# Row-tiled down-projection of the first FFN: two K=64 halves in separate PSUM banks, with the matching evacuation and handover to the qkv phase

A Trainium2 kernel in raw Bass, reviewed for correctness before it was run.

## The reference

~~~python
import jax
import jax.numpy as jnp
from jax import lax
import numpy as np
import jax, jax.numpy as jnp
D_MODEL = 2048
BATCH = 1
SEQ = 256
DEPTH = 1
D_MIX = D_MODEL
D_RWKV = D_MIX // 2
RWKV_HEAD = 64
RWKV_HEADS = D_RWKV // RWKV_HEAD
D_POOL = D_MIX - D_RWKV
POOL_WINDOWS = (2, 4, 8, 16)
N_POOL_GROUPS = len(POOL_WINDOWS)
POOL_GROUP = D_POOL // N_POOL_GROUPS
DECAY_LORA = max(32, int(round(1.8 * D_RWKV ** 0.5 / 32)) * 32)
AAA_LORA = max(32, int(round(1.8 * D_RWKV ** 0.5 / 32)) * 32)
GATE_LORA = max(32, int(round(0.6 * D_RWKV ** 0.8 / 32)) * 32)
RWKV_SPLITS = (D_RWKV, 2 * D_RWKV, 3 * D_RWKV, 3 * D_RWKV + DECAY_LORA, 3 * D_RWKV + DECAY_LORA + AAA_LORA)
N_RWKV_COLS = 3 * D_RWKV + DECAY_LORA + AAA_LORA + GATE_LORA
D_IN = N_RWKV_COLS + D_POOL
D_FF = ((8 * D_MODEL // 3 + 255) // 256) * 256
CONV_WIDTH = 3
N_MOD = 6
RMS_EPS = 1e-6
GN_EPS = 64e-5
L2_EPS = 1e-12
def _rmsnorm(x, g):
    xf = x.astype(jnp.float32)
    y = xf * lax.rsqrt(jnp.mean(xf * xf, axis=-1, keepdims=True) + RMS_EPS)
    return (y * g.astype(jnp.float32)).astype(x.dtype)
def _token_shift(z):
    return jnp.pad(z, ((0, 0), (1, 0), (0, 0)))[:, :-1]
def _wkv7_scan(r, w, k, v, a, b):
    B, T, H, N = r.shape
    def step(S, inp):
        r_t, w_t, k_t, v_t, a_t, b_t = inp
        sa = jnp.einsum('bhvk,bhk->bhv', S, a_t)
        S = S * w_t[:, :, None, :] + sa[..., None] * b_t[:, :, None, :] + v_t[..., None] * k_t[:, :, None, :]
        y = jnp.einsum('bhvk,bhk->bhv', S, r_t)
        return S, y
    xs = (jnp.moveaxis(r, 1, 0), jnp.moveaxis(w, 1, 0), jnp.moveaxis(k, 1, 0),
          jnp.moveaxis(v, 1, 0), jnp.moveaxis(a, 1, 0), jnp.moveaxis(b, 1, 0))
    S0 = jnp.zeros((B, H, N, N), jnp.float32)
    _, ys = lax.scan(step, S0, xs)
    return jnp.moveaxis(ys, 0, 1)
def _rwkv7_mixer(p, mu, w0, w2, a0, a2, g2, k_k, k_a, r_k, ln_w, ln_b):
    B, T, _ = p.shape
    f32 = jnp.float32
    p = p + mu * (_token_shift(p) - p)
    r, k, v, xw, xa, xg = jnp.split(p, list(RWKV_SPLITS), axis=-1)
    w = -jax.nn.softplus(-(w0 + jnp.tanh(xw) @ w2)) - 0.5
    a = jax.nn.sigmoid(a0 + xa @ a2)
    g = jax.nn.sigmoid(xg) @ g2
    def heads(z):
        return z.reshape(B, T, RWKV_HEADS, RWKV_HEAD)
    kk = heads(k * k_k).astype(f32)
    kk = kk / jnp.maximum(jnp.sqrt(jnp.sum(kk * kk, axis=-1, keepdims=True)), L2_EPS)
    k = k * (1.0 + (a - 1.0) * k_a)
    r_h, k_h, v_h, a_h = heads(r), heads(k), heads(v), heads(a)
    decay = jnp.exp(-jnp.exp(heads(w).astype(f32)))
    y = _wkv7_scan(r_h.astype(f32), decay, k_h.astype(f32), v_h.astype(f32),
                   -kk, kk * a_h.astype(f32))
    mean = jnp.mean(y, axis=-1, keepdims=True)
    var = jnp.mean(jnp.square(y - mean), axis=-1, keepdims=True)
    y = ((y - mean) * lax.rsqrt(var + GN_EPS)).reshape(B, T, D_RWKV)
    y = (y * ln_w.astype(f32) + ln_b.astype(f32)).astype(p.dtype)
    bonus = jnp.sum(r_h * k_h * r_k, axis=-1, keepdims=True) * v_h
    return (y + bonus.reshape(B, T, D_RWKV)) * g
def _pool_mixer(u, pool_w, pool_b, pool_scale):
    B, T, _ = u.shape
    uf = u.astype(jnp.float32).reshape(B, T, N_POOL_GROUPS, POOL_GROUP)
    cs = jnp.cumsum(uf, axis=1)
    pos = jnp.arange(1, T + 1, dtype=jnp.float32)
    outs = []
    for gi, win in enumerate(POOL_WINDOWS):
        c_g = cs[:, :, gi]
        lag = jnp.pad(c_g, ((0, 0), (win, 0), (0, 0)))[:, :T]
        mean = (c_g - lag) / jnp.minimum(pos, win)[None, :, None]
        outs.append(mean - uf[:, :, gi])
    z = jnp.stack(outs, axis=2).astype(u.dtype)
    z = jnp.einsum('btgc,gcd->btgd', z, pool_w) + pool_b
    return z.reshape(B, T, D_POOL) * pool_scale
def _conv_ffn(h, w_up, conv_w, conv_b, w_down):
    T = h.shape[1]
    u = h @ w_up
    up = jnp.pad(u, ((0, 0), (CONV_WIDTH - 1, 0), (0, 0)))
    y = conv_b
    for j in range(CONV_WIDTH):
        y = y + conv_w[j] * up[:, j:j + T]
    val, gate = jnp.split(y, 2, axis=-1)
    return (jax.nn.silu(gate) * val) @ w_down
def first_inputs(seed: int = 0) -> dict:
    key = jax.random.key(seed)
    ks = jax.random.split(key, 27)
    L = DEPTH
    def nrm(k, shape, scale):
        return jax.random.normal(k, shape, jnp.float32) * scale
    ratio = jnp.arange(D_RWKV, dtype=jnp.float32) / (D_RWKV - 1)
    w0 = (-7.0 + 5.0 * ratio ** 0.85 + 0.5)[None, :] + nrm(ks[5], (L, D_RWKV), 0.1)
    return {
        'x': nrm(ks[0], (BATCH, SEQ, D_MODEL), 1.0),
        'c': nrm(ks[1], (BATCH, D_MODEL), 1.0),
        'w_ada': nrm(ks[2], (L, D_MODEL, N_MOD * D_MODEL), D_MODEL ** -0.5),
        'b_ada': nrm(ks[3], (L, N_MOD * D_MODEL), 0.01),
        'norm1_g': 1.0 + nrm(ks[4], (L, D_MODEL), 0.05),
        'w_in': nrm(ks[6], (L, D_MODEL, D_IN), D_MODEL ** -0.5),
        'mu_shift': jax.random.uniform(ks[7], (L, N_RWKV_COLS), jnp.float32),
        'w0': w0,
        'w2': nrm(ks[8], (L, DECAY_LORA, D_RWKV), 0.5 * DECAY_LORA ** -0.5),
        'a0': nrm(ks[9], (L, D_RWKV), 0.1),
        'a2': nrm(ks[10], (L, AAA_LORA, D_RWKV), AAA_LORA ** -0.5),
        'g2': nrm(ks[11], (L, GATE_LORA, D_RWKV), GATE_LORA ** -0.5),
        'k_k': 0.85 + nrm(ks[12], (L, D_RWKV), 0.05),
        'k_a': 1.0 + nrm(ks[13], (L, D_RWKV), 0.05),
        'r_k': nrm(ks[14], (L, RWKV_HEADS, RWKV_HEAD), 0.1),
        'ln_x_w': 1.0 + nrm(ks[15], (L, D_RWKV), 0.05),
        'ln_x_b': nrm(ks[16], (L, D_RWKV), 0.01),
        'pool_w': nrm(ks[17], (L, N_POOL_GROUPS, POOL_GROUP, POOL_GROUP), POOL_GROUP ** -0.5),
        'pool_b': nrm(ks[18], (L, N_POOL_GROUPS, POOL_GROUP), 0.01),
        'pool_scale': 1.0 + nrm(ks[19], (L, D_POOL), 0.05),
        'w_out': nrm(ks[20], (L, D_MIX, D_MODEL), D_MIX ** -0.5),
        'norm2_g': 1.0 + nrm(ks[21], (L, D_MODEL), 0.05),
        'w_up': nrm(ks[22], (L, D_MODEL, 2 * D_FF), D_MODEL ** -0.5),
        'conv_w': nrm(ks[23], (L, CONV_WIDTH, 2 * D_FF), CONV_WIDTH ** -0.5),
        'conv_b': nrm(ks[24], (L, 2 * D_FF), 0.01),
        'w_down': nrm(ks[25], (L, D_FF, D_MODEL), D_FF ** -0.5),
        'norm_f_g': 1.0 + nrm(ks[26], (D_MODEL,), 0.05),
    }
def first_block(x, c, w_ada, b_ada, norm1_g, w_in, mu_shift, w0, w2, a0, a2, g2,
              k_k, k_a, r_k, ln_x_w, ln_x_b, pool_w, pool_b, pool_scale, w_out,
              norm2_g, w_up, conv_w, conv_b, w_down, norm_f_g):
    c_act = jax.nn.silu(c)
    for l in range(DEPTH):
        mod = c_act @ w_ada[l] + b_ada[l]
        sh1, sc1, gt1, sh2, sc2, gt2 = jnp.split(mod[:, None, :], N_MOD, axis=-1)
        h = _rmsnorm(x, norm1_g[l]) * (1.0 + sc1) + sh1
        p = h @ w_in[l]
        y_rwkv = _rwkv7_mixer(p[..., :N_RWKV_COLS], mu_shift[l], w0[l], w2[l], a0[l], a2[l],
                              g2[l], k_k[l], k_a[l], r_k[l], ln_x_w[l], ln_x_b[l])
        y_pool = _pool_mixer(p[..., N_RWKV_COLS:], pool_w[l], pool_b[l], pool_scale[l])
        mix = jnp.concatenate([y_rwkv, y_pool], axis=-1) @ w_out[l]
        x = x + gt1 * mix
        h = _rmsnorm(x, norm2_g[l]) * (1.0 + sc2) + sh2
        x = x + gt2 * _conv_ffn(h, w_up[l], conv_w[l], conv_b[l], w_down[l])
    return _rmsnorm(x, norm_f_g)
D_CONV = D_MODEL // 2
N_HEADS = 16
N_KV_HEADS = 4
HEAD_DIM = 64
D_ATTN = N_HEADS * HEAD_DIM
D_KV = N_KV_HEADS * HEAD_DIM
WINDOW = 128
BLOCK = 128
ROPE_THETA = 10000.0
N_BRANCH = 2
D_FF_2 = 5632
EPS = 1e-6
SPLIT_SIZES = (D_CONV, D_CONV, D_CONV, D_ATTN, D_KV, D_KV, D_MODEL, D_MODEL)
SPLIT_POINTS = tuple(int(p) for p in np.cumsum(SPLIT_SIZES)[:-1])
D_IN_PROJ = int(sum(SPLIT_SIZES))
def rmsnorm(x, g):
    xf = x.astype(jnp.float32)
    y = xf * lax.rsqrt(jnp.mean(xf * xf, axis=-1, keepdims=True) + EPS)
    return (y * g.astype(jnp.float32)).astype(x.dtype)
def centred_dwconv3(x, w):
    xp = jnp.pad(x, ((0, 0), (1, 1), (0, 0)))
    return xp[:, :-2] * w[0] + xp[:, 1:-1] * w[1] + xp[:, 2:] * w[2]
def rope(x, seq_len):
    half = HEAD_DIM // 2
    inv_freq = ROPE_THETA ** (-jnp.arange(0, half, dtype=jnp.float32) / half)
    ang = jnp.arange(seq_len, dtype=jnp.float32)[:, None] * inv_freq[None, :]
    cos = jnp.cos(ang)[None, :, None, :]
    sin = jnp.sin(ang)[None, :, None, :]
    xf = x.astype(jnp.float32)
    x1, x2 = xf[..., :half], xf[..., half:]
    out = jnp.concatenate([x1 * cos - x2 * sin, x2 * cos + x1 * sin], axis=-1)
    return out.astype(x.dtype)
def banded_window_attention(q, k, v, sink):
    b, s = q.shape[0], q.shape[1]
    nb = s // BLOCK
    grp = N_HEADS // N_KV_HEADS
    qb = q.reshape(b, nb, BLOCK, N_KV_HEADS, grp, HEAD_DIM)
    pad = ((0, 0), (BLOCK, BLOCK), (0, 0), (0, 0))
    kp = jnp.pad(k, pad).reshape(b, nb + 2, BLOCK, N_KV_HEADS, HEAD_DIM)
    vp = jnp.pad(v, pad).reshape(b, nb + 2, BLOCK, N_KV_HEADS, HEAD_DIM)
    kb = jnp.concatenate([kp[:, :-2], kp[:, 1:-1], kp[:, 2:]], axis=2)
    vb = jnp.concatenate([vp[:, :-2], vp[:, 1:-1], vp[:, 2:]], axis=2)
    scale = HEAD_DIM ** -0.5
    scores = jnp.einsum('bnqkgd,bnskd->bnkgqs', qb, kb).astype(jnp.float32) * scale
    blk = jnp.arange(nb)[:, None, None]
    qpos = blk * BLOCK + jnp.arange(BLOCK)[None, :, None]
    kpos = (blk - 1) * BLOCK + jnp.arange(3 * BLOCK)[None, None, :]
    mask = (jnp.abs(kpos - qpos) <= WINDOW) & (kpos >= 0) & (kpos < s)
    scores = jnp.where(mask[None, :, None, None], scores, -jnp.inf)
    sk = sink.astype(jnp.float32).reshape(1, 1, N_KV_HEADS, grp, 1)
    m = jnp.maximum(jnp.max(scores, axis=-1), sk)
    p = jnp.exp(scores - m[..., None])
    denom = jnp.sum(p, axis=-1) + jnp.exp(sk - m)
    p = (p / denom[..., None]).astype(v.dtype)
    out = jnp.einsum('bnkgqs,bnskd->bnqkgd', p, vb)
    return out.reshape(b, s, N_HEADS, HEAD_DIM)
def second_inputs(seed: int = 0) -> dict:
    key = jax.random.key(seed)
    ks = jax.random.split(key, 16)
    f32 = jnp.float32
    def nrm(k, shape, fan_in):
        return jax.random.normal(k, shape, f32) * (fan_in ** -0.5)
    x = jax.random.normal(ks[0], (BATCH, SEQ, D_MODEL), f32)
    return {
        "x": x,
        "norm_mix_g": 1.0 + 0.02 * jax.random.normal(ks[1], (DEPTH, D_MODEL), f32),
        "w_in": nrm(ks[2], (DEPTH, D_MODEL, D_IN_PROJ), D_MODEL),
        "b_gate": 0.02 * jax.random.normal(ks[3], (DEPTH, N_BRANCH * D_MODEL), f32),
        "conv_a_w": nrm(ks[4], (DEPTH, CONV_WIDTH, D_CONV), CONV_WIDTH),
        "w_out_a": nrm(ks[5], (DEPTH, D_CONV, D_MODEL), D_CONV),
        "sink_logits": 0.5 * jax.random.normal(ks[6], (DEPTH, N_HEADS), f32),
        "w_o_attn": nrm(ks[7], (DEPTH, D_ATTN, D_MODEL), D_ATTN),
        "w_mix_out": nrm(ks[8], (DEPTH, D_MODEL, D_MODEL), D_MODEL),
        "norm_ffn_g": 1.0 + 0.02 * jax.random.normal(ks[9], (DEPTH, D_MODEL), f32),
        "ffn_w_up": nrm(ks[10], (DEPTH, D_MODEL, 2 * D_FF_2), D_MODEL),
        "ffn_conv_w": nrm(ks[11], (DEPTH, CONV_WIDTH, 2 * D_FF_2), CONV_WIDTH),
        "ffn_conv_b": 0.02 * jax.random.normal(ks[12], (DEPTH, 2 * D_FF_2), f32),
        "ffn_w_down": nrm(ks[13], (DEPTH, D_FF_2, D_MODEL), D_FF_2),
        "norm_final_g": 1.0 + 0.02 * jax.random.normal(ks[14], (D_MODEL,), f32),
    }
def second_block(x, norm_mix_g, w_in, b_gate, conv_a_w, w_out_a, sink_logits, w_o_attn,
              w_mix_out, norm_ffn_g, ffn_w_up, ffn_conv_w, ffn_conv_b, ffn_w_down,
              norm_final_g):
    b, s, _ = x.shape
    h = x
    for l in range(DEPTH):
        u = rmsnorm(h, norm_mix_g[l])
        z = u @ w_in[l]
        b_a, c_a, v_a, q, k, v, gl_a, gl_b = jnp.split(z, SPLIT_POINTS, axis=-1)
        y_a = (b_a * centred_dwconv3(c_a * v_a, conv_a_w[l])) @ w_out_a[l]
        q = rope(q.reshape(b, s, N_HEADS, HEAD_DIM), s)
        k = rope(k.reshape(b, s, N_KV_HEADS, HEAD_DIM), s)
        v = v.reshape(b, s, N_KV_HEADS, HEAD_DIM)
        att = banded_window_attention(q, k, v, sink_logits[l])
        y_b = att.reshape(b, s, D_ATTN) @ w_o_attn[l]
        g_a = jax.nn.sigmoid(gl_a + b_gate[l, :D_MODEL])
        g_b = jax.nn.sigmoid(gl_b + b_gate[l, D_MODEL:])
        h = h + (g_a * y_a + g_b * y_b) @ w_mix_out[l]
        u2 = rmsnorm(h, norm_ffn_g[l])
        up = centred_dwconv3(u2 @ ffn_w_up[l], ffn_conv_w[l]) + ffn_conv_b[l]
        a, gv = up[..., :D_FF_2], up[..., D_FF_2:]
        h = h + (jax.nn.silu(a) * gv) @ ffn_w_down[l]
    return rmsnorm(h, norm_final_g)
def setup_inputs(seed=0):
    out = dict(first_inputs(seed))
    for name, value in second_inputs(seed + 1).items():
        if name != "x":
            out[name + "_2"] = value
    return out
def reference(
    x, c, w_ada, b_ada, norm1_g, w_in, mu_shift, w0, w2, a0, a2, g2, k_k, k_a, r_k, ln_x_w,
    ln_x_b, pool_w, pool_b, pool_scale, w_out, norm2_g, w_up, conv_w, conv_b, w_down, norm_f_g,
    norm_mix_g_2, w_in_2, b_gate_2, conv_a_w_2, w_out_a_2, sink_logits_2, w_o_attn_2,
    w_mix_out_2, norm_ffn_g_2, ffn_w_up_2, ffn_conv_w_2, ffn_conv_b_2, ffn_w_down_2,
    norm_final_g_2,
):
    x = first_block(
        x, c, w_ada, b_ada, norm1_g, w_in, mu_shift, w0, w2, a0, a2, g2, k_k, k_a, r_k, ln_x_w,
        ln_x_b, pool_w, pool_b, pool_scale, w_out, norm2_g, w_up, conv_w, conv_b, w_down,
        norm_f_g,
    )
    return second_block(
        x, norm_mix_g_2, w_in_2, b_gate_2, conv_a_w_2, w_out_a_2, sink_logits_2, w_o_attn_2,
        w_mix_out_2, norm_ffn_g_2, ffn_w_up_2, ffn_conv_w_2, ffn_conv_b_2, ffn_w_down_2,
        norm_final_g_2,
    )
_drawn_inputs = setup_inputs
def setup_inputs(seed=0):
    import zlib
    import numpy as np
    out = dict(_drawn_inputs(seed))
    spreads = {}
    factors = {'a0': 3.887,
     'ln_x_w': 3.633,
     'ln_x_b': 8.0,
     'pool_b': 8.0,
     'conv_b': 7.147,
     'norm_mix_g_2': 2.962,
     'b_gate_2': 8.0,
     'sink_logits_2': 64.0,
     'norm_ffn_g_2': 14.03,
     'ffn_conv_b_2': 13.757,
     'norm_final_g_2': 7.875}
    for name, (base, spread) in spreads.items():
        noise = np.random.default_rng([zlib.crc32(name.encode()), seed]).standard_normal(out[name].shape)
        drawn = base * np.exp(spread * noise) if base else spread * noise
        out[name] = jnp.asarray(drawn.astype(out[name].dtype))
    for name, factor in factors.items():
        out[name] = (out[name] * factor).astype(out[name].dtype)
    return out
~~~

## The kernel before

This version passed the check below.

Parts that the change does not touch are left out, as marked.

~~~python
from contextlib import ExitStack
import concourse.bass as bass
from concourse import mybir
ALU = mybir.AluOpType
ACT = mybir.ActivationFunctionType
AX = mybir.AxisListType
F32 = mybir.dt.float32
F32R = mybir.dt.float32r
P = 128
T = 256
DM = 2048
KT = DM // P
HEAD = 64
DR = DM // 2
NR = DR // P
DFF = 5632
NF = DFF // P
NPOOL = 4
GATE = 160
LORA = 64
CH = 64
CHUNK = 2048
HALF = CHUNK // 2
RING = 4
DKT = 15
NGROUP = 4
NQ = 16
NKV = 4
RMS_EPS = 1e-6
GN_EPS = 64e-5
L2_EPS = 1e-12
EXP_HALF = 0.6065306597126334
MASKED = -1.0e30
ADA0 = 2 * KT
LORA_CHUNKS = 3
SEGMENTS = 5
SEG_HALVES = 12
PHASES = [("pool", 8), ("lora", 3), ("wkv", 24), ("woutp", 8), ("wout", 8), ("up1", 88), ("down1", 48), ("qkv", 12), ("cvb", 24),
          ("gates", 32), ("ao", 16), ("mix", 16), ("up2", 88), ("down2", 48)]
FIRST_CHUNK = {}
# ... lines 41 to 44 left out
N_WEIGHT_CHUNKS = _n
POOL_ADA = {n: 2 if n in (10, 12) else 1 for n in range(14)}
OPEN_ADA = {6: 2, 8: 2, 10: 2}
SEGMENT_ADA = 14
PE_VECTORS = 5
LATE = 5
LATE_FIRST, LATE_END = 2, 2 + KT
# ... lines 52 to 73 left out
ORDER = raw_order()
N_RING = len(ORDER)
N_RAW = 6 * KT + N_WEIGHT_CHUNKS
PLACE = [r for r, (what, _) in enumerate(ORDER) if what == "w"]
ADA_PLACE = [r for r, (what, _) in enumerate(ORDER) if what == "ada"]
LAST_ADA = ADA_PLACE[-1]
VECTORS = (1, 0, 2, 3, 4, 5)
# ... lines 81 to 88 left out
RAW = [6 * KT + raw_place(at) for at in range(N_WEIGHT_CHUNKS)]
# ... lines 90 to 98 left out
TILES = {"pool": 8, "lora": 3, "wkv": 24, "woutp": 16, "wout": 16, "up1": 88, "down1": 16, "qkv": 12, "cvb": 24, "gates": 32, "ao": 32,
         "mix": 16, "up2": 88, "down2": 16}
FIRST_TILE = {}
# ... lines 102 to 105 left out
HALVES = {"pool": 2, "lora": 2, "wkv": 2, "up1": 2, "qkv": 2, "cvb": 2, "gates": 2, "ao": 1, "up2": 2}
PARAMS = [("c", KT), ("b_ada", 6 * KT), ("norm1_g", KT), ("mu", 27), ("w0", NR), ("a0", NR), ("k_k", NR), ("k_a", NR),
# ... lines 108 to 111 left out
PCOL = {}
# ... lines 113 to 116 left out
N_PARAM = _n
C_RES = {"ident": 0, "ones": 128, "headones": 256, "eps": 384, "rms_eps": 384, "gn_eps": 385}
N_CRES = 386
C_WKV = {"prod": 0, "level": 256, "eye": 640, "scan": 704}
N_CWKV = 960
C_ATT = {"cos": 0, "sin": 256, "rot": 512, "band": 640}
N_CATT = 1152
SCRATCH = 2048
LORA_AT = {3: (0, 1), 4: (2,), 5: (3,)}
OPEN_FIRST = 2
OPEN_PREPARATION = {4: (1, 4), 7: (7,), 8: (8,), 9: (9,), 10: (10, 14)}
HALF_STEPS = (0, 1, 3, 4, 5, 7, 8, 9, 11, 12, 13, 15)
# ... lines 129 to 153 left out
PAIRS = {0: ((0, 1), (2, 3)), 1: ((0, 2), (1, 3))}
LAST_WKV = FIRST_CHUNK["wkv"] + SEG_HALVES // 2 * (SEGMENTS - 1) - 1
# ... lines 156 to 159 left out
FOUR_ORDER = {"pool": range(KT), "lora": range(KT), "wout": range(NR), "up1": range(KT), "qkv": range(KT), "up2": range(KT)}
def blocks_program(nc, stream, x_in, param_in, lora_in, pool_w_in, pool_inv_in, res_in, wkv_in, att_in, out):
    with ExitStack() as ctx:
        def sb(name, shape, dt=F32):
            return ctx.enter_context(nc.sbuf_tensor(name, shape, dt))
        def sem(name):
            return ctx.enter_context(nc.semaphore(name))
# ... lines 167 to 271 left out
        bank = [ctx.enter_context(nc.psum_tensor(f"bank{n}", [P, 512], F32)) for n in range(4)]
        banks4 = ctx.enter_context(nc.psum_tensor("banks4", [P, 4, 512], F32))
# ... lines 274 to 310 left out
        pool_z, pool_mm, pool_out = sem("pool_z"), sem("pool_mm"), sem("pool_out")
        rot_mm, roped, vt_mm, vt_ready = sem("rot_mm"), sem("roped"), sem("vt_mm"), sem("vt_ready")
        score_mm, masked, shifted, expd, divided = sem("score_mm"), sem("masked"), sem("shifted"), sem("expd"), sem("divided")
        av_mm, av_ready = sem("av_mm"), sem("av_ready")
        kk_half, kk_raw, normed_y, convolved = sem("kk_half"), sem("kk_raw"), sem("normed_y"), sem("convolved")
        yahi_ready, ya_ready, merged, small_out = sem("yahi_ready"), sem("ya_ready"), sem("merged"), sem("small_out")
        pt_mm, pt_ready, o_mm, oahi_ready, oa_ready = sem("pt_mm"), sem("pt_ready"), sem("o_mm"), sem("oahi_ready"), sem("oa_ready")
        def tile_bank(t):
            if isinstance(t, tuple):
                return bank[4 + t[1]][:, :]
            for phase in ("up1", "up2"):
                n = t - FIRST_TILE[phase]
                if 0 <= n < TILES[phase]:
                    return bank[(0, 1, 4, 5)[n % 4]][:, :]
            n = t - FIRST_TILE["woutp"]
            if 0 <= n < TILES["woutp"]:
                return bank[(1, 3, 0)[n % 3]][:, :]
            n = t - FIRST_TILE["wout"]
            if 0 <= n < TILES["wout"]:
                return bank[4 + n % 4][:, :]
            n = t - FIRST_TILE["ao"]
            if 0 <= n < TILES["ao"] and n % 4 < 2:
                return bank[(3, 7)[n % 4]][:, :]
            return bank[t % 2][:, :]
        def large_half(t):
            return tile_bank(t)[:, 0:T]
        def small_half(t):
            return tile_bank(t)[:, T:2 * T]
        def pcol(name, n, count=1):
            return par[:, bass.ds(PCOL[name] + n, count)] if not isinstance(n, int) else par[:, PCOL[name] + n:PCOL[name] + n + count]
        def one(t, n):
            if isinstance(n, int):
                return t[:, n]
            return t[:, bass.ds(n, 1)].rearrange("p o n -> p (o n)")
        def col(t, n):
            return t[:, n:n + 1] if isinstance(n, int) else t[:, bass.ds(n, 1)]
        def flat(t):
            return t.rearrange("p a b -> p (a b)")
        def half(e):
            return slice(64 * e, 64 * e + 64)
        def level_out(level):
            return banks4[:, 0:2, 0:256].rearrange("p b (s x) -> p b s x" if level % 2 else "p b (s x) -> p s b x", s=2)
        def by_head(t):
            return t.rearrange("p a (b n) -> p (a b) n", n=HEAD)
        def four_pairs(t):
            return t[:].rearrange("p (a b m) t -> p a b (m t)", a=2, b=2)
        def kept(t, n):
            return t[:, n:n + 2] if isinstance(n, int) else t[:, bass.ds(n, 2)]
        FILLS = ["h0", "h1", "mixed", "h2", "u1", "gmix", "u2"]
        SUMS = ["x0", "x1", "x2", "x4", "x5"]
        READ_BEFORE = {"mixed": 2 * FIRST_CHUNK["woutp"], "h2": 2 * FIRST_CHUNK["up1"]}
        def make_chain(eng, counter):
            now = {"n": 0, "i": 0, "per": 0, "due": 0}
            def link(ins):
                now["n"] += 1
                ins.then_inc(counter, 1)
                eng.wait_ge(counter, now["n"] + now["per"] * now["i"])
            def enter(i, start, per):
                now["due"] = now["n"] + per
                now["n"] -= per * start
# ... lines 371 to 380 left out
        def _(sp):
# ... lines 382 to 391 left out
            def freed(r):
                what, n = ORDER[r]
                if what == "w":
                    sp.wait_ge(lo_ready, 2 * n + 2)
                else:
                    sp.wait_ge(ada_used, n + 1)
# ... lines 398 to 442 left out
            for phase, end in zip(later, ends):
# ... lines 444 to 448 left out
                def period(i):
                    for q in range(RING):
                        sp.wait_ge(lo_ready, 2 * (c0 + q) + 2 + 2 * RING * i)
                        load((looped + q, i, RING))
                if phase == "up1":
# ... lines 454 to 466 left out
        def _(pe):
            def product(k, i, dh, t, blocks, pair, starts, stops, ready=None):
                pe.wait_ge(lo_ready, k + 1 + dh * i)
                mm = blocks_product(k, t, blocks, pair, starts, stops, ready)
                mm.then_inc(half_used, 1)
            def blocks_product(k, t, blocks, pair, starts, stops, ready=None):
                for n, (b, kt) in enumerate(blocks):
                    if ready is not None:
                        pe.wait_ge(a_ready, ready + kt + 1)
                    wh, wl = whi[:, k % RING, b], wlo[:, k % RING, b]
                    last = n == len(blocks) - 1
                    nc.tensor.matmul(tile_bank(t), wh, flat(pair[:, kt]), start=starts and n == 0, stop=False)
                    mm = nc.tensor.matmul(small_half(t), wl, pair[:, kt, 0], start=False, stop=stops and last)
                return mm
            def tile_wait(t, i, dt, banks=2):
                if t >= 2:
                    pe.wait_ge(tile_sum, t + 1 - banks + dt * i)
            def full_half(phase, n, i, per_iter, fill=None, free=False):
                k = 2 * FIRST_CHUNK[phase] + n
                t = FIRST_TILE[phase] + n // 2
                if n % 2 == 0 and not free:
                    tile_wait(t, i, per_iter, 4 if phase in ("up1", "up2") else 2)
                ready = 16 * FILLS.index(fill) if fill is not None and n < 2 else None
                product(k, i, 2 * per_iter, t, [(b, 8 * (n % 2) + b) for b in range(8)], gated2 if phase == "mix" else act2,
                        n % 2 == 0, n % 2 == 1, ready)
            def first_four(phase, fill, norm=None, behind=None, filled=0):
                order = FOUR_ORDER[phase]
                f = FILLS.index(fill)
                for half in range(len(order) // 2):
                    if norm is not None and half == 2:
                        stat(norm)
                    if norm is not None and half == 4:
                        spread_norm(norm)
                    k = 2 * FIRST_CHUNK[phase] + half
                    pe.wait_ge(lo_ready, k + 1)
                    for n in range(4 * (half // 2), 4 * (half // 2) + 4):
                        if half % 2 == 0:
                            pe.wait_ge(a_ready, 16 * f + filled + n + 1)
                        for j in range(2):
                            mm = blocks_product(k, (phase, 2 * (half % 2) + j), [(4 * j + n % 4, order[n])], act2,
                                                n == 0, n == len(order) - 1)
                    mm.then_inc(half_used, 1)
                    if behind is not None:
                        behind(half)
            def ada_chunk(n):
                r, kt = ADA_PLACE[n], n % KT
                pe.wait_ge(raw_full[r % RING], 16 * (r // RING + 1))
                if kt == 0 and n // KT:
                    pe.wait_ge(ada_copied, n // KT)
                src = raw[:, r % RING].rearrange("p k n -> p (k n)")
                for g in range(4):
                    mm = nc.tensor.matmul(ada[32 * g:32 * g + 32, :], crep[:, kt], src[:, 512 * g:512 * g + 512],
                                          start=kt == 0, stop=kt == KT - 1, tile_position=(0, 32 * g))
                mm.then_inc(ada_used, 1)
            def ada_turn(n):
                pe.wait_ge(ada_copied, n + 1)
                for b in range(4):
                    mm = nc.tensor.transpose(aux[:, b * P:(b + 1) * P], ada_row[:, b * P:(b + 1) * P], ident)
                mm.then_inc(ada_turned, 1)
            def ada_late():
# ... lines 527 to 572 left out
            for n in range(8, 16):
                full_half("pool", n, 0, 0, free=n < 12)
                behind_pool(n)
                if n == 14:
                    pe.wait_ge(mod_ready, 1)
                    ada_turn(1)
            pe.wait_ge(tile_sum, FIRST_TILE["pool"] + 4)
            first_four("lora", "h1")
            def lora_decay(j):
# ... lines 582 to 806 left out
            def quarter(s, q):
                h = wkv_half(s, q // 2)
                k = 2 * FIRST_CHUNK["wkv"] + h
                if s == SEGMENTS - 1:
# ... lines 811 to 813 left out
                    if q == 0:
                        pe.wait_ge(tile_sum, t - 1)
                    if q == 2:
                        pe.wait_ge(ada_copied, PE_VECTORS)
                    if q % 2 == 0:
                        tile_wait(t, 0, 0, 3)
                        pe.wait_ge(lo_ready, k + 1)
                    blocks = [(b, NR + b) for b in range(4 * (q % 2), 4 * (q % 2) + 4)]
                    mm = blocks_product(k, t, blocks, act2, q % 2 == 0, q % 2 == 1)
                    if q % 2 == 1:
                        mm.then_inc(half_used, 1)
                    return
                t = FIRST_TILE["wkv"] + h // 2
                if h % 2 == 0 and q % 2 == 0:
                    tile_wait(t, 0, 0)
                if q % 2 == 0:
                    pe.wait_ge(lo_ready, k + 1)
                blocks = [(b, 8 * rows_half(k) + b) for b in range(4 * (q % 2), 4 * (q % 2) + 4)]
                mm = blocks_product(k, t, blocks, act2, q % 4 == 0, q % 4 == 3)
                if q % 2 == 1:
                    mm.then_inc(half_used, 1)
            def pool_step(j):
                pe.wait_ge(pool_z, j + 1)
# ... lines 837 to 844 left out
            def opening():
                pe.wait_ge(tile_sum, FIRST_TILE["lora"])
                chunks = iter(range(ADA0, ADA0 + KT))
                for n in range(OPEN_FIRST, SEG_HALVES):
                    full_half("wkv", n, 0, 0, free=n < OPEN_FIRST + 4)
                    for j in LORA_AT.get(n, ()):
                        if j == 0:
                            pe.wait_ge(lora_loaded, 16)
                            pe.wait_ge(lora_act, 1)
                            pe.wait_ge(tile_sum, FIRST_TILE["lora"] + 4)
                        lora_decay(j)
                    if n == 6:
# ... lines 857 to 878 left out
                            next(steps)
                        for q in quarters(s, n, part):
                            quarter(s, q)
                        if part == 1 and n % 2 == 0 and n < SEGMENT_ADA and not last:
                            for a in (n, n + 1):
                                ada_chunk(ADA0 + sum(OPEN_ADA.values()) + SEGMENT_ADA * (s - 1) + a)
                        if not last:
                            next(steps)
                        if n == 10 and part == 0 and not last:
                            kk_spread(s)
                    if n == 2 and s > 1:
                        pe.wait_ge(bonus_added, s)
                        ada_turn(s)
                    if n == 7 and not last:
                        kk_step(s)
                    if n == 15 and not last:
                        bonus_step(s)
            opening()
            for s in range(1, SEGMENTS):
                segment(s)
            def loop(phase, body, times, fill, first=0):
                with pe.Fori(first, times) as i:
                    for n in range(2 * body):
                        full_half(phase, n, i, body, fill)
            def down(phase, which):
                def body(i):
                    for j in range(4):
                        t = FIRST_TILE[phase] + j
                        tile_wait(t, i, 4)
                        for c in range(3):
                            if j == 0:
                                pe.wait_ge(ff_ready, which * NF + min(DKT * c + DKT, NF))
                            k0 = 2 * (FIRST_CHUNK[phase] + 3 * j + c)
                            n = min(NF - DKT * c, DKT)
                            product(k0, i, 24, t, [(b, DKT * c + b) for b in range(8)], ff2, c == 0, False)
                            product(k0 + 1, i, 24, t, [(b - 8, DKT * c + b) for b in range(8, n)], ff2,
                                    False, c == 2)
                with pe.Fori(0, 4) as i:
                    body(i)
            pe.wait_ge(y_ready, NGROUP)
            first_four("wout", "mixed", filled=NR)
            for n in range(4, TILES["wout"]):
                t = FIRST_TILE["wout"] + n
                tile_wait(t, 0, 0, 4)
                product(2 * FIRST_CHUNK["wout"] + n, 0, 0, t, [(b, b) for b in range(NR)], act2, True, True)
            stat("x1")
            spread_norm("x1")
            first_four("up1", "h2")
            for n in range(8):
                full_half("up1", n, 1, 4, free=n < 4)
            loop("up1", 4, LATE_END, None, LATE_FIRST)
            ada_late()
            loop("up1", 4, 22, None, LATE_END)
            ada_turn(LATE)
            down("down1", 0)
            first_four("qkv", "u1", "x2")
            for n in range(8, 24):
                full_half("qkv", n, 0, 0, free=n < 12)
            def branches(i):
                for n in range(24):
                    full_half("cvb", n, i, 12)
            branches(0)
            pe.wait_ge(att_loaded, 16)
            pe.wait_ge(tile_sum, FIRST_TILE["cvb"])
            for p in range(2):
                mm = nc.tensor.matmul(work[0][:, p * T:(p + 1) * T], rot, qkv[:, 8 + p], start=True, stop=True)
            mm.then_inc(rot_mm, 1)
            for s in range(2):
                for p in range(2):
                    mm = nc.tensor.transpose(work[1][:, s * 256 + p * P:s * 256 + (p + 1) * P],
                                             qkv[:, 10 + p, s * P:(s + 1) * P], ident)
            mm.then_inc(vt_mm, 1)
            branches(1)
            def attend(n, i, kv):
                j = 4 * kv + i
                if n == 0:
                    pe.wait_ge(roped, j + 2)
                    nc.tensor.matmul(work[0][:, 0:T], rot, one(qkv, 4 * kv + i), start=True, stop=True).then_inc(rot_mm, 1)
                if n == 1:
                    pe.wait_ge(roped, j + 3)
# ... lines 959 to 999 left out
            with pe.Fori(0, 4) as i:
                for n in range(8):
                    k = 2 * FIRST_CHUNK["ao"] + n
                    t = FIRST_TILE["ao"] + n
                    tile_wait(t, i, 8, 4)
                    pair = ya2 if n % 2 == 0 else oa2
                    product(k, i, 8, t, [(b, b) for b in range(8)], pair, True, True)
# ... lines 1007 to 1014 left out
        SCALED = {"lora": 0, "wkv": 3, "up1": 3 + 6 * NGROUP, "up2": 3 + 6 * NGROUP + 2 * NF}
        @block.scalar
        def _(act):
            def cut_hi(k, i=0, dh=0, dr=0):
# ... lines 1019 to 1022 left out
                if k >= RING:
                    act.wait_ge(half_used, k - RING + 1 + dh * i)
                rows = slice(8 * rows_half(k), 8 * rows_half(k) + 8)
                nc.scalar.activation(whi[:, k % RING], raw[:, r % RING, rows], ACT.Copy)\
# ... lines 1027 to 1029 left out
            def done(phase, n, i, body):
                act.wait_ge(half_used, 2 * FIRST_CHUNK[phase] + n + 1 + 2 * body * i)
            def std(name):
                act.wait_ge(stat_ready, SUMS.index(name) + 1)
                nc.scalar.activation(row_norm, aux[:, 0:2], ACT.Sqrt, bias=rms_eps, scale=1.0 / DM).then_inc(std_ready, 1)
            def fill_hi(fill, shift, phase=None):
                f = FILLS.index(fill)
                if fill in READ_BEFORE:
                    act.wait_ge(half_used, READ_BEFORE[fill])
                def four(i):
                    if fill == "h1" and i % 2 == 0:
                        act.wait_ge(half_used, 2 * FIRST_CHUNK["lora"] - 1 + i // 2)
                    for q in range(4):
                        act.wait_ge(normed, 16 * (f if f < 2 else f - 1) + q + 1 + 4 * i)
# ... lines 1044 to 1085 left out
            def lora_scaled(j):
                act.wait_ge(tile_sum, FIRST_TILE["lora"] + j + 1)
                nc.scalar.activation(lora_x[:, j], joined[:, j % 2], ACT.Identity, scale=om_mu[:, j:j + 1]).then_inc(scaled, 1)
            def lora_sigmoid(j):
# ... lines 1090 to 1102 left out
            def shifted_tile(s, m):
                if s == SEGMENTS - 1 or m >= 6:
                    return
                t = FIRST_TILE["wkv"] + wkv_tile(s, m)
                act.wait_ge(tile_sum, t + 1)
                dst = (kraw, rraw, vraw)[m // 2][:, m % 2]
                if s and m == 0:
# ... lines 1110 to 1168 left out
            def pool_outputs(j):
                act.wait_ge(pool_mm, j + 1)
                for d in range(2):
                    nc.scalar.activation(mix[:, NR + 2 * j + d], work[j][:, d * T:(d + 1) * T], ACT.Identity,
                                         scale=pcol("pool_scale", 2 * j + d), bias=pbs[:, 2 * j + d:2 * j + d + 1])\
                        .then_inc(pool_out, 1)
            def mixed_high(first, count):
                nc.scalar.activation(ahi[:, first:first + count], mix[:, first:first + count], ACT.Copy).then_inc(ahi_ready, count)
            def segment(s):
                g, last = s - 1, s == SEGMENTS - 1
                for n in range(0 if s else OPEN_FIRST, 17):
# ... lines 1180 to 1222 left out
                    if s == SEGMENTS - 2 and n == 15:
                        act.wait_ge(half_used, READ_BEFORE["mixed"] - 1)
                        act.wait_ge(pool_out, 2 * NPOOL)
                        mixed_high(NR, 4)
# ... lines 1227 to 1241 left out
            def residual_square(phase, name, j, i):
                act.wait_ge(tile_sum, FIRST_TILE[phase] + j + 1 + 4 * i)
                s = SUMS.index(name)
                if j < 2 and isinstance(i, int) and i == 0:
# ... lines 1246 to 1254 left out
                if name == "x5":
                    act.wait_ge(sq_ready, 16 * s + j + 1 + 4 * i)
                    nc.scalar.activation(one(x, j + 4 * i), one(x, j + 4 * i), ACT.Copy, scale=pcol("norm_final_g", j + 4 * i))\
                        .then_inc(weighed, 1)
            def up(phase, conv, bias, tap, which):
                def tap_tile(j, i):
                    act.wait_ge(tile_sum, FIRST_TILE[phase] + j + 1 + 4 * i)
                    nc.scalar.activation(yb[:, j], joined[:, j % 2], ACT.Identity, scale=pcol(conv, 3 * j + tap + 12 * i),
                                         bias=pcol(bias, j + 4 * i)).then_inc(scaled, 1)
                def silu(p, i):
                    act.wait_ge(tapped, 2 * which * NF + 2 * p + 2 + 4 * i)
                    nc.scalar.activation(yb[:, 2 * p + 1], yb[:, 2 * p + 1], ACT.Silu).then_inc(silu_ready, 1)
                def high(p, i):
                    act.wait_ge(gated, which * NF + p + 1 + 2 * i)
                    nc.scalar.activation(one(ffhi, p + 2 * i), ft[:, p], ACT.Copy).then_inc(ffhi_ready, 1)
                def body(i):
# ... lines 1271 to 1409 left out
        def _(dve):
# ... lines 1411 to 1421 left out
            def done(phase, n, i, body):
                dve.wait_ge(half_used, 2 * FIRST_CHUNK[phase] + n + 1 + 2 * body * i)
            def join(dst, phase, j, i=0, per=0, four=False, root=None):
                if four:
                    dve.wait_ge(half_used, 2 * FIRST_CHUNK[phase] + 8)
                else:
                    dve.wait_ge(half_used, 2 * FIRST_CHUNK[phase] + (j + 1) * HALVES[phase] + HALVES[phase] * per * i)
                halves = tile_bank((phase, j) if four else FIRST_TILE[phase] + j).rearrange("p (h t) -> p t h", h=2)
                if root is None:
                    nc.vector.tensor_reduce(dst, halves, AX.X, ALU.add).then_inc(tile_sum, 1)
                else:
                    link(nc.vector.tensor_reduce(dst, halves, AX.X, ALU.add))
                    nc.vector.tensor_tensor(dst, dst, root, ALU.mult).then_inc(tile_sum, 1)
            def reciprocal_std(name):
                dve.wait_ge(std_ready, SUMS.index(name) + 1)
# ... lines 1437 to 1483 left out
            def mod_columns(n):
# ... lines 1485 to 1488 left out
                nc.vector.tensor_tensor(dst, src, bias, ALU.add).then_inc(mod_ready, 1)
            def norm_scale(n, which, ready, name):
                dve.wait_ge(mod_ready, ready)
                link(nc.vector.scalar_tensor_tensor(out=gs[:, n], in0=mod[:, which], scalar=1.0, in1=pcol(name, 0, KT),
# ... lines 1493 to 1677 left out
            def joined_tile(s, m):
                if s == SEGMENTS - 1:
                    dve.wait_ge(half_used, 2 * FIRST_CHUNK["woutp"] + m + 1)
                    residual_tile("woutp", m, 0, 2)
                    return
                t = FIRST_TILE["wkv"] + wkv_tile(s, m)
                dve.wait_ge(half_used, 2 * FIRST_CHUNK["wkv"] + 2 * wkv_tile(s, m) + 2)
                halves = tile_bank(t).rearrange("p (h t) -> p t h", h=2)
                nc.vector.tensor_reduce(joined[:, t % 2], halves, AX.X, ALU.add).then_inc(tile_sum, 1)
            def shifted_tile(s, m):
                if s == SEGMENTS - 1 or m >= 6:
# ... lines 1689 to 1692 left out
            def segment(s):
                last = s == SEGMENTS - 1
                for n in range(0 if s else OPEN_FIRST, 17):
# ... lines 1696 to 1735 left out
                    if s and n == 1:
                        bonus_value(s - 1)
                    if s > 1 and n == 3:
                        mod_columns(s)
                    if s == 0:
                        for step in OPEN_PREPARATION.get(n, ()):
                            preparation(step, 0)
                    elif not last:
                        preparation(n, s)
                    elif n == 13:
                        dve.wait_ge(mixed, NGROUP - 1)
                        mixed_low(0, 6, NR)
            def mixed_low(first, count, at):
                dve.wait_ge(ahi_ready, 16 * FILLS.index("mixed") + at + count)
                nc.vector.tensor_tensor(alo[:, first:first + count], mix[:, first:first + count],
                                        ahi[:, first:first + count].bitcast(F32), ALU.subtract).then_inc(a_ready, count)
            def residual_tile(phase, j, i, scale):
                t = FIRST_TILE[phase] + j
                dst = one(x, j + 4 * i)
                def add(half):
                    if scale is None:
                        return nc.vector.tensor_tensor(dst, half, dst, ALU.add)
                    return nc.vector.scalar_tensor_tensor(out=dst, in0=half, scalar=col(mod[:, scale], j + 4 * i), in1=dst,
                                                          op0=ALU.mult, op1=ALU.add)
                link(add(small_half(t)))
                add(large_half(t)).then_inc(tile_sum, 1)
            shifted_tile(0, 0)
            for s in range(SEGMENTS):
                segment(s)
                if s == SEGMENTS - 1:
                    norm_scale(1, 4, 5, "norm2_g")
            dve.wait_ge(mixed, NGROUP)
            mixed_low(6, 2, NR + 6)
            def residual(phase, scale, ahead=None):
                def body(i):
                    for n in range(8):
                        lead(phase, n, i, 4)
                        if n % 2 == 0 and ahead is not None and not (n == 0 and isinstance(i, int)):
                            low_ahead(*ahead, n // 2 - 1 + 4 * i)
                        if n % 2 == 1:
                            done(phase, n, i, 4)
                            residual_tile(phase, n // 2, i, scale)
                body(0)
                with dve.Fori(1, 4) as i:
                    enter(i, 1, 4)
                    body(i)
                    leave(1, 3)
                if ahead is not None:
                    low_ahead(*ahead, KT - 1)
            def up(phase, conv, taps, which, root=None):
                def gate(p, i):
                    dve.wait_ge(silu_ready, which * NF + p + 1 + 2 * i)
                    nc.vector.tensor_tensor(ft[:, p], yb[:, 2 * p + 1], yb[:, 2 * p], ALU.mult).then_inc(gated, 1)
                def low(p, i):
                    dve.wait_ge(ffhi_ready, which * NF + p + 1 + 2 * i)
                    nc.vector.tensor_tensor(one(fflo, p + 2 * i), ft[:, p], one(ffhi, p + 2 * i).bitcast(F32),
                                            ALU.subtract).then_inc(ff_ready, 1)
                def taps_of(j, i):
                    dve.wait_ge(scaled, SCALED[phase] + j + 1 + 4 * i)
# ... lines 1795 to 1802 left out
                def late_row(g, i):
# ... lines 1804 to 1806 left out
                    nc.vector.scalar_tensor_tensor(out=late_sum[:, g], in0=late_in[:, g], scalar=col(crep[:, :, 0], i - LATE_FIRST),
                                                   in1=late_sum[:, g], op0=ALU.mult, op1=ALU.add).then_inc(late_added, 1)
                def body(i, late=False):
                    for n in range(8):
                        lead(phase, n, i, 4)
# ... lines 1812 to 1827 left out
                def joined_tile(j, i):
                    if j + 4 * i >= 2:
                        dve.wait_ge(tapped, 2 * which * NF + j + 4 * i - 1)
                    join(joined[:, j % 2], phase, j, i, 4, four=i == 0, root=root)
                def second():
# ... lines 1833 to 1863 left out
                    dve.wait_ge(late_added, 2)
                    with dve.Fori(LATE_FIRST, LATE_END) as i:
                        enter(i, LATE_FIRST, 4 if root is None else 8)
                        body(i, late=True)
                        leave(LATE_FIRST, KT)
                first = LATE_END if which == 0 else 2
                with dve.Fori(first, 22) as i:
                    enter(i, first, 4 if root is None else 8)
                    body(i)
                    leave(first, 22 - first)
                taps_of(3, 21)
                gate(1, 21)
                low(1, 21)
            def down(phase, scale, ahead=None):
                def body(i):
                    for j in range(4):
                        for n in range(6 * j, 6 * j + 6):
                            lead(phase, n, i, 12)
                            if n == 6 * j + 1 and ahead is not None and (j or not isinstance(i, int) or i):
                                low_ahead(*ahead, j - 1 + 4 * i)
                        done(phase, 6 * j + 5, i, 12)
                        residual_tile(phase, j, i, scale)
                body(0)
                with dve.Fori(1, 3) as i:
                    enter(i, 1, 4)
                    body(i)
                    leave(1, 2)
                body(3)
                if ahead is not None:
                    low_ahead(*ahead, KT - 1)
            def scaled_x(name, kt):
                nc.vector.scalar_tensor_tensor(out=x[:, kt], in0=x[:, kt], scalar=pcol(name, kt), in1=rstd,
                                               op0=ALU.mult, op1=ALU.mult).then_inc(xnew, 1)
            for n in range(4):
                lead("wout", n, 0, 0)
            done("wout", 3, 0, 0)
            for j in range(4):
                residual_tile("wout", j, 0, 2)
            for n in range(4, TILES["wout"]):
                lead("wout", n, 0, 0)
                done("wout", n, 0, 0)
                residual_tile("wout", n, 0, 2)
            reciprocal_std("x1")
            spread_done("x1")
            fill_lo("h2", lambda n: col(gs[:, 1], n), 3, phase="up1")
            up("up1", "conv_w", ((1, 1), (0, 2)), 0)
            nc.vector.memset(eps_sum, RMS_EPS).then_inc(derived, 1)
            nc.vector.memset(eps_twice, RMS_EPS * RMS_EPS).then_inc(derived, 1)
            link(nc.vector.tensor_tensor(gs[:, 0], pcol("norm_f_g", 0, KT), pcol("norm_mix_g", 0, KT), ALU.mult))
# ... lines 1913 to 1937 left out
            def branches(i):
                for n in range(24):
# ... lines 1940 to 1942 left out
                    if n % 2 == 1:
                        join(yb[:, 0] if n % 6 == 1 else yb[:, 3], "cvb", n // 2, i, 12, root=root_twice)
                        dve.wait_ge(tile_sum, t + 1 + 12 * i)
                    if n % 6 == 3:
                        link(nc.vector.tensor_tensor(yb[:, 1], yb[:, 3], yb[:, 0], ALU.mult))
# ... lines 1948 to 2026 left out
            with dve.Fori(0, 4) as i:
                enter(i, 0, 8)
                for n in range(8):
# ... lines 2030 to 2034 left out
                    nc.vector.tensor_tensor(yb[:, 2 * part + n % 2], large_half(t), prob[:, part, n % 2], ALU.add)\
                        .then_inc(tile_sum, 1)
                    dve.wait_ge(tile_sum, t + 1 + 8 * i)
                    link(nc.vector.tensor_tensor(yb[:, 2 * part + n % 2], yb[:, 2 * part + n % 2], one(gates[:, :, n % 2], ct),
                                                 ALU.mult))
# ... lines 2040 to 2063 left out
        def _(pool):
# ... lines 2065 to 2088 left out
            for j in range(NPOOL):
                pool.wait_ge(tile_sum, FIRST_TILE["pool"] + 2 * j + 2)
                if j == NPOOL - 1:
                    pool.wait_ge(a_ready, 16 * (FILLS.index("h1") + 1))
# ... lines 2093 to 2142 left out
def _constants():
# ... lines 2144 to 2156 left out
    cos, sin = np.tile(np.cos(ang), (4, 1)), np.tile(np.sin(ang), (4, 1))
# ... lines 2158 to 2165 left out
def kernel(**inputs):
# ... lines 2167 to 2238 left out
    args = [nc.dram_tensor(k, v.shape, F32, kind="ExternalInput").ap() for k, v in arrays.items()]
    args.append(nc.dram_tensor("out_0_dram", (P, KT, T), F32, kind="ExternalOutput").ap())
# ... lines 2241 to 2245 left out
~~~

## The change

Each 128-row contraction of the first block's down-projection is split into two 64-row matmuls placed on separate row groups of the PE array, so that weight loads and matmuls of the two groups can overlap. The lower half accumulates in bank 0 or 1 as before, and the upper half accumulates in bank 6 or 7. The Vector engine adds all four partial results of a tile, gated, into the residual. The qkv phase waits for the last down-projection tile before it takes banks 6 and 7.

~~~diff
--- before.py
+++ after.py
@@ -331,8 +331,10 @@
             n = t - FIRST_TILE["ao"]
             if 0 <= n < TILES["ao"] and n % 4 < 2:
                 return bank[(3, 7)[n % 4]][:, :]
             return bank[t % 2][:, :]
+        def half_bank(t, e):
+            return bank[6 * e + t % 2][:, :]
         def large_half(t):
             return tile_bank(t)[:, 0:T]
         def small_half(t):
             return tile_bank(t)[:, T:2 * T]
@@ -498,8 +500,10 @@
                     if norm is not None and half == 4:
                         spread_norm(norm)
                     k = 2 * FIRST_CHUNK[phase] + half
                     pe.wait_ge(lo_ready, k + 1)
+                    if phase == "qkv" and half == 1:
+                        pe.wait_ge(tile_sum, FIRST_TILE["qkv"])
                     for n in range(4 * (half // 2), 4 * (half // 2) + 4):
                         if half % 2 == 0:
                             pe.wait_ge(a_ready, 16 * f + filled + n + 1)
                         for j in range(2):
@@ -899,8 +903,33 @@
             def loop(phase, body, times, fill, first=0):
                 with pe.Fori(first, times) as i:
                     for n in range(2 * body):
                         full_half(phase, n, i, body, fill)
+            def halves_product(k, i, t, blocks, starts, stops):
+                pe.wait_ge(lo_ready, k + 1 + 24 * i)
+                for n, (b, kt) in enumerate(blocks):
+                    first, last = starts and n == 0, stops and n == len(blocks) - 1
+                    for e in range(2):
+                        nc.tensor.matmul(half_bank(t, e), whi[half(e), k % RING, b], ff2[half(e), kt].rearrange("p a t -> p (a t)"),
+                                         start=first, stop=False, tile_position=(64 * e, 0))
+                    for e in range(2):
+                        mm = nc.tensor.matmul(half_bank(t, e)[:, T:2 * T], wlo[half(e), k % RING, b], ff2[half(e), kt, 0],
+                                              start=False, stop=last, tile_position=(64 * e, 0))
+                mm.then_inc(half_used, 1)
+            def down_halves(phase, which):
+                def body(i):
+                    for j in range(4):
+                        t = FIRST_TILE[phase] + j
+                        tile_wait(t, i, 4)
+                        for c in range(3):
+                            if j == 0:
+                                pe.wait_ge(ff_ready, which * NF + min(DKT * c + DKT, NF))
+                            k0 = 2 * (FIRST_CHUNK[phase] + 3 * j + c)
+                            n = min(NF - DKT * c, DKT)
+                            halves_product(k0, i, t, [(b, DKT * c + b) for b in range(8)], c == 0, False)
+                            halves_product(k0 + 1, i, t, [(b - 8, DKT * c + b) for b in range(8, n)], False, c == 2)
+                with pe.Fori(0, 4) as i:
+                    body(i)
             def down(phase, which):
                 def body(i):
                     for j in range(4):
                         t = FIRST_TILE[phase] + j
@@ -929,9 +958,9 @@
             loop("up1", 4, LATE_END, None, LATE_FIRST)
             ada_late()
             loop("up1", 4, 22, None, LATE_END)
             ada_turn(LATE)
-            down("down1", 0)
+            down_halves("down1", 0)
             first_four("qkv", "u1", "x2")
             for n in range(8, 24):
                 full_half("qkv", n, 0, 0, free=n < 12)
             def branches(i):
@@ -1756,8 +1785,11 @@
                     if scale is None:
                         return nc.vector.tensor_tensor(dst, half, dst, ALU.add)
                     return nc.vector.scalar_tensor_tensor(out=dst, in0=half, scalar=col(mod[:, scale], j + 4 * i), in1=dst,
                                                           op0=ALU.mult, op1=ALU.add)
+                if phase == "down1":
+                    link(add(half_bank(t, 1)[:, 0:T]))
+                    link(add(half_bank(t, 1)[:, T:2 * T]))
                 link(add(small_half(t)))
                 add(large_half(t)).then_inc(tile_sum, 1)
             shifted_tile(0, 0)
             for s in range(SEGMENTS):
@@ -1884,9 +1916,9 @@
                         done(phase, 6 * j + 5, i, 12)
                         residual_tile(phase, j, i, scale)
                 body(0)
                 with dve.Fori(1, 3) as i:
-                    enter(i, 1, 4)
+                    enter(i, 1, 12 if phase == "down1" else 4)
                     body(i)
                     leave(1, 2)
                 body(3)
                 if ahead is not None:
~~~

## The check

The check is the build for the chip, then a run in the instruction-level simulator with its race detector on. The run must end, and the outputs must be finite and agree with the reference within bounds. The ways it can end:

A. it passes
B. a data race: two accesses to the same memory (SBUF, PSUM or DRAM) that nothing orders, a PSUM bank conflict among them
C. a semaphore race: a wait that different increments can meet, or an increment or clear that is not ordered with a wait and can change what the wait sees
D. deadlock or hang: instructions wait on each other for ever, whether the build finds the cycle, the simulator stops, or the run times out
E. NaN or inf turns up in an output or on the way
F. wrong values: finite, but they differ from the reference by more than the check allows
G. a read of memory that was never written or still holds another tile's data, or an access out of bounds
H. the build refuses the kernel: no space, an operand or instruction that the hardware rules do not allow, or a check of the builder such as low-precision accumulation
I. the chip stops the program with an error

## The review, before the run

**Banks 6 and 7 before `down1`.** `half_bank(t, e)` gives `bank[6 * e + t % 2]`, so the new banks are 6 and 7.
- Their last visible users are the four opening tiles of `up1`, through `tile_bank((phase, j))` = `bank[4 + j]`. Later `up1` tiles use `(0, 1, 4, 5)`.
- The first `down1` tile is number 8+3+24+16+16+88 = 155. `tile_wait(t, i, 4)` asks `tile_sum >= 154`, which lies far past the joins of those opening tiles.
- `aux` cannot be bank 6 or 7. `first_four` runs `stat(norm)` while banks 4 to 7 hold open sums, and `ada_turn` fills a whole bank of `aux`. So `ada_turn(LATE)` just before the phase does not collide.

**Banks 6 and 7 inside `down1`.**
- Tile t+2 reuses the pair of tile t. The wait is `tile_sum >= t + 1` for the next-but-one tile, and the trip adds 4.
- `tile_sum` is raised only by the last add of `residual_tile`. The three earlier reads are each closed by `link`, so all four reads are finished by then.

**Banks 6 and 7 after `down1`.**
- `first_four("qkv", ...)` writes banks 4 and 5 in half 0, and 6 and 7 from half 1. The new wait on `FIRST_TILE["qkv"]` (171) stands before half 1, so every `down1` tile has been read.
- Banks 0 and 1 come later with `free=n < 12`. That is behind `stat("x2")`, which should need every summed tile.

**Can the new wait hang?** The Vector engine needs `half_used` for the last `down1` half, and PE has issued that before qkv. For its leads, a ring of four needs only the use of half k−4. It would have to run six halves ahead to need qkv half 1. The old code already needed all of x2 at half 2.

**Row tiles sharing a bank.** The PSUM page of the Trainium skill says that two row tiles of one tiling mode writing one bank × quadrant collide. Here e=0 always writes bank 0 or 1, and e=1 always writes 6 or 7. Within a bank, the large and small products come from the same row tile, in order.

**Accumulation flags.** Only the first large product per bank has `start=first`. It covers all 512 columns, so the small product with `start=False` adds onto written columns. Each bank opens its own group.

**Semaphore counts on PE.** `halves_product` waits `k + 1 + 24 * i`, as `product` did with `dh=24`. It increments `half_used` once, on the last matmul. The TensorE page says matmuls complete in program order, so this covers e=0 too. `ada_chunk` already relies on that with four column tiles.

**Vector chain.** There are now three links per tile and four tiles per trip, so 12. `enter(i, 1, 12 if phase == "down1" else 4)` agrees. The old 4 shows that `lead` and `low_ahead` add none. Trips 0 and 3 use integer `i` and need no period.

**Values.** Rows 0–63 and 64–127 of `whi`, `wlo` and `ff2` are paired alike. Bank e holds hi·hi in columns 0–255 and the cross terms in 256–511. All four are scaled by the same `mod` column and added to x once. Only the fp32 order changes. Each add has one PSUM input.

**Shapes and names.** `ff2[half(e), kt]` is [64, 2, 256] and flattens to 512 columns. The name `half` inside `first_four` and `add` is local, so `half(e)` resolves to the slice helper.

**Least trust.** `tile_position=(64 * e, 0)` is applied to the split weights, which appear to be float32r. The visible precedent for an explicit position is column tiling only. The operands start at partitions 0 and 64, the output at 0, and M is 128, so position and operands agree. The PSUM page notes that float32r forces the full column group, which M=128 already uses. The hidden part of `leave` is the second such place, but other loops pass it periods of 4 and 8.

Chances: A 0.81, B 0.05, C 0.01, D 0.03, E 0.01, F 0.03, G 0.01, H 0.04, I 0.01.

Forecast: A

## The result

The version passed the check. It also gave the right result on a Trainium2 chip.

## Which parts matter

Each of these was run through the same check:

- the change without its part at lines 502 to 502 (from `for n in range(4 * (half // 2), 4 * (half // 2) + 4):`) of the kernel before: failed with a data race ("PsumBankConflict: PSUM bank conflict (core 0): DVE READ(banks4) and the earlier PE WRITE(banks4) both use PSUM bank 6, partitions 0-31, and nothing orders them: the earlier instruction is PE instruction #9358 and engine DVE is only synchronized with PE instructions through #9340. Two engines may not access one 2048-byte PSUM bank within the same 32-partition quadrant at the same time, reads included and whether or not their bytes overlap (here partitions 0-127 on PE and 0-127 on DVE): the bank is one single-ported RAM per partition and the hardware does ")

## Why

**The handover of banks 6 and 7 to qkv is the part the runs decide.** `down1` has 16 tiles, numbers 155 to 170 when the entries of `TILES` are summed. `half_bank(t, 1)` is `bank[6 + t % 2]`, so tile 170 leaves its upper-half sums in bank 6 and tile 169 leaves its in bank 7. In `first_four("qkv", "u1", "x2")`, half 0 writes tiles `("qkv", 0)` and `("qkv", 1)`, which are banks 4 and 5. Half 1 writes `("qkv", 2)` and `("qkv", 3)`, which are banks 6 and 7.

Apart from the new wait, `first_four` waits before the matmuls of half 1 only for weights through `lo_ready` and, in half 0, for the first four u1 tiles. Nothing printed makes either need the last `down1` tiles to have been read. `stat(norm)` comes only at half 2. In the kernel before, `down1` used banks 0 and 1 alone, so this order was enough.

The new line `pe.wait_ge(tile_sum, FIRST_TILE["qkv"])` waits for 171 summed tiles, the last `down1` tile included. Without it the check failed with a conflict between "DVE READ(banks4) and the earlier PE WRITE(banks4)" on bank 6, and said that "nothing orders them". That fits the overlap just counted. The report does not say which tile DVE was reading.

The same wait also covers banks 0 and 1, because the `full_half` calls for qkv come later in PE's program.

**Reuse inside the phase.** `tile_wait(t, i, 4)` waits for `t - 1 + 4 * i` sums, so tile t starts once tile t−2 has been read. Each trip has four tiles, an even number, so the alternation of `t % 2` continues across trips. In `residual_tile`, `tile_sum` is raised only by `add(large_half(t)).then_inc(tile_sum, 1)`, for `down1` after three linked reads. If the increment sat on an earlier add, a bank could be rewritten under a later read (not run).

**Two row groups, two banks.** The PSUM page of the Trainium skill ("PSUM — Partial Sum Buffer") says writes from different row tiles into one bank and quadrant at the same time collide. Here the two values of `e` differ by six banks, and the two products of one `e` use the same row group. A `half_bank` that ignored `e` would break this (not run).

**Accumulation flags.** `start=first` stands only on the large product, whose 512 columns fill the bank. The small product adds with `start=False` onto columns already written. A second start in the same bank would clear the written bits and lose a partial sum (not run).

**Completion.** One `half_used` per `halves_product` keeps the period at 24 per trip. DVE waits for the sixth half of each tile before it reads any of its banks.

**The Vector chain.** `residual_tile` now makes three links for `down1`, four tiles per trip, so 12. `enter(i, 1, 12 if phase == "down1" else 4)` matches. With 4, the second trip of the dynamic loop would wait for counts eight too low, so consecutive adds into the same x tile could be unordered. Whether the builder would refuse this first is not settled: part of the chain helper is left out, and it was not run.

**Values.** All four partial sums get the same `mod` column and are added to x once, so only the fp32 rounding changes: the sums are grouped differently and the gate multiplies four partial sums where it multiplied two.

**Not settled.** One run with a part removed is shown, and it covers only the qkv wait. The other slips above are argued from code. Nothing shown measures whether the two row groups overlap or save time.

## On a chip

Nothing shown says whether the simulator checks that row-tiled matmuls running side by side stay clear of each other in PSUM; the PSUM page says that writes from two row tiles into one bank and quadrant raise an error on silicon, or at one or two columns give wrong sums silently. Here the chip run gave the right result, which agrees with the separate banks in `half_bank`. Nothing shown gives a timing.

## The review in hindsight

The forecast was right. The deciding step was "`first_four("qkv", ...)` writes banks 4 and 5 in half 0, and 6 and 7 from half 1. The new wait on `FIRST_TILE["qkv"]` (171) stands before half 1, so every `down1` tile has been read." The run without that wait confirms it: the conflict appears on bank 6, between PE and DVE.

The review also asked whether the new wait could hang, and closed that by noting that PE has already issued the last `down1` half by then and that the Vector engine's leads would have to run six halves ahead to need qkv half 1. The pass agrees.

One small weakness: for banks 0 and 1 it relied on `stat("x2")`, "which should need every summed tile", although the body of `stat` is left out. The printed code closes the point without it, since PE has already passed the wait for 171 before any `full_half("qkv", ...)`.

It ranked `tile_position` as least trusted but found that position and operands agree, and the pass and the chip run bear that out. The one removal shown concerns the bank handover, where leaving out one wait broke the kernel, and the review treated that place correctly.

## What to carry to other kernels

When a phase takes additional PSUM banks, look both ways: who used those banks before it, and which later phase takes them next under waits that were sized for the old bank set. Here the next phase writes banks 6 and 7 from half 1, while its `stat("x2")` stands at half 2, one half too late, and one wait on the evacuation count was what kept PE off a bank DVE was still reading. When matmuls are split over row groups, give each group its own bank, since the PSUM page says two row tiles writing one bank and quadrant at once collide.
